# A change to a kernel

A Trainium2 kernel in raw Bass. Each change is traced through the code before it is run; then its result is given, and at the end why.

## The inputs

From the reference program:

~~~python
D_MODEL = 1024
BATCH = 1
SEQ = 256
DEPTH = 2
GRID_W = 64
CTX_LEN = 256
D_MIX = D_MODEL
CONF_W = D_MIX // 4
SCONV_W = D_MIX // 4
LRU_W = D_MIX // 2
MIX_HEAD_DIM = 64
MIX_HEADS = D_MIX // MIX_HEAD_DIM
CONF_K = 31
SCONV_K = 3
LRU_CONV_K = 4
CONF_PAD = ((CONF_K - 1) // 2, (CONF_K - 1) // 2)
SCONV_PAD = ((SCONV_K - 1) // 2, (SCONV_K - 1) // 2)
LRU_PAD = (LRU_CONV_K // 2, LRU_CONV_K - 1 - LRU_CONV_K // 2)
LRU_HEAD_DIM = 64
LRU_HEADS = LRU_W // LRU_HEAD_DIM
LRU_C = 8.0
D_FF = ((8 * D_MODEL // 3 + 127) // 128) * 128
N_EXPERTS = 8
TOP_K = 2
N_DENSE = (DEPTH + 1) // 2
N_MOE = DEPTH // 2
EPS = 1e-6
SPLITS = (CONF_W, 2 * CONF_W, 2 * CONF_W + SCONV_W, 2 * CONF_W + 2 * SCONV_W,
          2 * CONF_W + 3 * SCONV_W, 2 * CONF_W + 3 * SCONV_W + LRU_W)
W_IN_COLS = 2 * CONF_W + 3 * SCONV_W + 2 * LRU_W
C_X_START = SPLITS[4]
C_X_END = SPLITS[5]
kernel_name = 'hybrid_conformer_shortconv_rglru_moe_dit'
~~~

The reference program's inputs, by name, type and shape:

~~~text
x: float32 [1, 256, 1024]
c: float32 [1, 1024]
ctx: float32 [1, 256, 1024]
c_ctx: float32 [1024]
w_mod: float32 [2, 1024, 6144]
b_mod: float32 [2, 6144]
g_norm1: float32 [2, 1024]
g_norm2: float32 [2, 1024]
w_in: float32 [2, 1024, 2304]
conf_w: float32 [2, 31, 256]
conf_b: float32 [2, 256]
conf_ln_g: float32 [2, 256]
conf_ln_b: float32 [2, 256]
sconv_w: float32 [2, 3, 256]
lru_conv_w: float32 [2, 4, 512]
lru_conv_b: float32 [2, 512]
lru_wa: float32 [2, 2, 8, 64, 64]
lru_ba: float32 [2, 2, 512]
lru_wx: float32 [2, 2, 8, 64, 64]
lru_bx: float32 [2, 2, 512]
lru_lam: float32 [2, 2, 512]
g_mix: float32 [2, 1024]
w_out: float32 [2, 1024, 1024]
ffn_w1: float32 [1, 1024, 2816]
ffn_w3: float32 [1, 1024, 2816]
ffn_w2: float32 [1, 2816, 1024]
router_w: float32 [1, 1024, 8]
router_b: float32 [1, 8]
moe_w1: float32 [1, 8, 1024, 2816]
moe_w3: float32 [1, 8, 1024, 2816]
moe_w2: float32 [1, 8, 2816, 1024]
g_final: float32 [1024]
~~~

## The kernel

This version passes the check below. Parts that the changes do not touch are left out, as marked.

~~~python
import concourse.bass as bass
from concourse import mybir
from contextlib import ExitStack
F32 = mybir.dt.float32
F32R = mybir.dt.float32r
I32 = mybir.dt.int32
U32 = mybir.dt.uint32
ALU = mybir.AluOpType
ACT = mybir.ActivationFunctionType
AXX = mybir.AxisListType.X
P = 128
D = 1024
KD = D // P
NC = 256
NX = 256
T = NC + NX
# ... lines 17 to 19 left out
KF = DFF // P
# ... lines 21 to 34 left out
HEADS = D // 64
# ... lines 36 to 40 left out
SPL = 3
WIN_ORDER = [0, 1, 4, 3, 2, 5, 6, 7, 8]
NWIN, NWOUT = 9, 4
UP, DOWN = 2 * KF // 2, KF // 2
PER_EXPERT = UP + DOWN
GROUPS = 4
MOD_W = 32
MOD_K = 4
START_MODS = [(0, 0), (0, 1)]
MIX_MODS = {0: ([(0, 2), (0, 3)], [(0, 4), (0, 5)]), 1: ([(1, 2), (1, 3)], [(1, 4), (1, 5)])}
NORM_MODS = [(1, 0), (1, 1)]
RING = 3
E_SLOT = [j % RING for j in range(PER_EXPERT)]
# ... lines 54 to 84 left out
    for name, rows in parts:
# ... lines 86 to 89 left out
TABLES, COLS = [], 0
# ... lines 91 to 113 left out
            self.marks[name] = self.n
        return 1
SPLIT = [("w_in", 0, c) for c in WIN_ORDER] + [("w_out", 0, c) for c in range(NWOUT)]
for _g in range(2):
# ... lines 118 to 123 stand in the diff
    if c == ("w_out", 0, NWOUT - 1):
        return [(l, q, kq) for l, q in NORM_MODS for kq in range(MOD_K)]
    return []
def schedule():
    chunks = [("mod", l, q, kq) for l, q in START_MODS for kq in range(MOD_K)] + SPLIT[:SPL]
    for n, c in enumerate(SPLIT):
        chunks += SPLIT[n + SPL:n + SPL + 1]
        chunks += [("mod",) + m for m in mods_after(c)]
# ... lines 132 to 136 left out
def program(nc, a, out, known, marks):
    def at(*name):
        return known[name] if known else 1
    ctx = ExitStack()
    with ctx:
# ... lines 142 to 151 left out
        ident = sb("ident", [P, P])
        ones_d = sb("ones_d", [P, P])
        ones_h = sb("ones_h", [P, KD, HEADS])
        eps = sb("eps", [P, 1])
        idle = sb("idle", [P, 1])
# ... lines 157 to 173 left out
        sq = sb("sq", [P, 2, T])
        hid_s = nc.alloc_sbuf_tensor_at("hid_s", [P, 512], F32, offset=cursor[0])
        lt = nc.alloc_sbuf_tensor_at("lt", [P, 4, 16], F32, offset=cursor[0])
        rs = sb("rs", [P, T])
        area = cursor[0]
        h_hi = sb("h_hi", [P, KD, T], F32R)
# ... lines 180 to 211 left out
        y_hi = sb("y_hi", [P, D], F32R)
        y_lo = sb("y_lo", [P, D], F32R)
# ... lines 214 to 252 left out
        before = sb("before", [P, P])
# ... lines 254 to 271 left out
        bank = [ctx.enter_context(nc.psum_tensor(f"bank{i}", [P, 512], F32)) for i in range(8)]
        MOD, STAT = bank[6], bank[7]
        pe_done, act_done, dve_done, pool_done = sem("pe_done"), sem("act_done"), sem("dve_done"), sem("pool_done")
# ... lines 275 to 290 left out
        def free_name(c):
            return ("lo", ORD[c]) if c in ORD else ("used",) + c
        def free_sem(c):
            return dve_done if c in ORD else pe_done
        lo = [0, NC]
        streams = [(0, 1), (1,)]
        def tok(s):
            return slice(s * NC, (s + 1) * NC)
# ... lines 299 to 304 stand in the diff
            v = vp[:, t, NC + 2 * CONF_PAD:].rearrange("p (r w) -> p r w", r=ROWS)
            return v[:, :, k:k + GRID]
        def padded_v(t, s, k):
# ... lines 308 to 313 left out
        def weights(c):
# ... lines 315 to 320 left out
            if c[0] == "w_out":
                return a["w_out"][l].rearrange("(k p) c -> p k c", p=P)[:, :, 256 * c[2]:256 * c[2] + 256]
            if c[0] == "down":
                w = a["ffn_w2"][0].rearrange("(k p) c -> p k c", p=P)
                return w[:, KG * l:KG * l + KG, P * c[2]:P * c[2] + P]
            raise ValueError(c)
        pe_n, act_n, dve_n, pool_n = (Count(marks) for _ in range(4))
        fpe_n, fact_n, fdve_n = (Count(marks) for _ in range(3))
# ... lines 329 to 334 stand in the diff
                       (1, 0): (6, 1), (1, 1): (7, 0), (1, 2): (4, 0), (1, 3): (4, 1), (1, 4): (5, 0),
                       (1, 5): (5, 1)}[l, q]
            return bank[b][:, 256 * half:256 * half + 256]
        def mod_slot(l, q):
            return (6 * l + q) % 2
        def evacuated(c):
            if c[0] == "w_in" and c[2] != 3:
                return act_done, at("evac", ORD[c])
# ... lines 343 to 357 left out
        def y_low(i8, l, ts, dve, V):
            dve.wait_ge(act_done, at("y_hi", l, i8))
            V.scalar_tensor_tensor(h_lo[:, i8, ts], y[:, i8, ts], colv("g_mix", 8 * l + i8),
                                   h_hi[:, i8, ts].bitcast(F32), ALU.mult, ALU.subtract)\
                .then_inc(dve_done, dve_n("y_lo", l, i8))
        block = ctx.enter_context(nc.Block())
        @block.sync
        def _(sp):
            def load(c):
# ... lines 367 to 370 left out
                if c[0] == "up":
                    dst = slot.rearrange("p (k w c) -> p k w c", k=KD, w=2)
                    f = P * (KG * c[1] + c[2])
                    for w, name in enumerate(("ffn_w1", "ffn_w3")):
                        src = a[name][0].rearrange("(k p) c -> p k c", p=P)[:, :, f:f + P]
                        sp.dma_start(dst[:, :, w, :], src).then_inc(raw_in[n % RAW], 16)
                else:
                    k = {"mod": 2, "down": KG}.get(c[0], KD)
                    dst = slot[:, 0:width(c)].rearrange("p (k c) -> p k c", k=k)
                    sp.dma_start(dst, weights(c)).then_inc(raw_in[n % RAW], 16)
            def gate_weights(l):
                for w, name in enumerate(("lru_wa", "lru_wx")):
                    for d in range(2):
                        src = a[name][l, d].rearrange("(t u) i j -> u i t j", u=2)
# ... lines 385 to 391 left out
            first = MOD_K * len(START_MODS)
# ... lines 393 to 401 left out
            def expert_chunk(e, j, slot, landed):
                if j < UP:
                    m, k0, nk, c0, nc_ = UPC[j]
                    src = a[("moe_w1", "moe_w3")[m]][0].rearrange("e (k p) c -> (e k) p c", p=P)
                    src = src[bass.ds(e * KD + k0, nk), :, c0:c0 + nc_]
                    sp.dma_start(slot.rearrange("p (k c) -> p k c", k=nk), src.rearrange("k p c -> p k c"))\
                      .then_inc(landed[E_SLOT[j]], 16)
                else:
                    src = a["moe_w2"][0].rearrange("e (k p) c -> (e k) p c", p=P)
                    src = src[bass.ds(e * KF + 2 * (j - UP), 2), :, :]
# ... lines 412 to 414 left out
            last = {E_SLOT[j]: j for j in range(PER_EXPERT)}
# ... lines 416 to 559 left out
        def _(pe):
            def mm(dst, lhsT, rhs, first, last):
                return nc.tensor.matmul(dst, lhsT, rhs, start=first, stop=last)
# ... lines 563 to 566 left out
            def tables(n):
                _, rows, _ = TABLES[n]
# ... lines 569 to 582 left out
            def columns(l, q):
                pe.wait_ge(dve_done, at("mod_row", l, q))
                if (l, q) == START_MODS[0]:
                    pe.wait_ge(pool_done, at("fold"))
                for t in range(2):
                    o = 96 * l + 16 * q + 8 * t
                    i = mm(MOD[:, o:o + 8], mrow[:, mod_slot(l, q), P * t:P * t + P], fold[:, :], True, True)
                i.then_inc(pe_done, pe_n("mod_col", l, q))
            def modulation(l, q):
                rows = mod_rows(l, q)
                for kq in range(MOD_K):
                    c = ("mod", l, q, kq)
                    slot = POS[c] % RAW
                    pe.wait_ge(raw_in[slot], arrived[c])
                    for kk in range(2):
                        for g in range(GROUPS):
                            o = D * kk + 256 * g
                            i = mm(rows[MOD_W * g:MOD_W * g + MOD_W, :], cc[:, 2 * kq + kk, :], raw[:, slot, o:o + 256],
                                   kq == kk == 0, kq == MOD_K - 1 and kk == 1)
                    i.then_inc(pe_done, pe_n("used", *c))
            def mean_square(l, w, ts, blocks):
                for d in blocks:
                    pe.wait_ge(act_done, at("sq", l, w, d))
                    for g in range(GROUPS):
                        tokens, cols = quarter(ts, g)
                        i = mm(STAT[32 * g:32 * g + 32, cols], ones_d[:, 0:32], sq[:, d % 2, tokens], d == 0, d == KD - 1)
                    i.then_inc(pe_done, pe_n("ms", l, w, d))
            def broadcast(dst, ts, done, count, *name):
                for g in range(GROUPS):
                    tokens, cols = quarter(ts, g)
                    i = mm(dst[:, tokens], ident[:, 32 * g:32 * g + 1].to_broadcast([P, P]), rs[:, cols], True, True)
                i.then_inc(done, count(*name))
            def inverse_root(l, w, ts):
                pe.wait_ge(dve_done, at("r", l, w))
                broadcast(STAT, ts, pe_done, pe_n, "rs", l, w)
            def take(c):
                s = ORD[c]
                pe.wait_ge(dve_done, at("lo", s))
# ... lines 621 to 636 stand in the diff
                    pe.wait_ge(act_done, at("cc"))
                    pe.wait_ge(dve_done, at("xT", "in", KD - 1))
                    modulation(*START_MODS[0])
                    pe.wait_ge(dve_done, at("PT_early"))
                    mean_square(l, 1, slice(0, T), range(KD))
                    inverse_root(l, 1, slice(0, T))
                    modulation(*START_MODS[1])
# ... lines 644 to 648 left out
                for n, c in enumerate(WIN_ORDER):
                    project(("w_in", l, c), slice(0, T) if c in (5, 6) else ts, ("h_lo", l, 1) if n == 0 else None)
                    if l == n == 0:
                        pe.wait_ge(table_in, 16 * sum(len(parts) for parts, _, _ in TABLES[1:]))
# ... lines 653 to 655 left out
                        i.then_inc(pe_done, pe_n("tables"))
                pe.wait_ge(gate_in, 8 * 16 * (l + 1))
                for q in range(8):
# ... lines 659 to 663 left out
                    else:
                        pe.wait_ge(act_done, at("gate_read", l, q - 2))
                    for w in range(2):
                        i = mm(bank[2 * (q % 2) + w][:, :], G[:, 8 * d + 4 * w + t, :], xc[:, t, :], True, True)
                    i.then_inc(pe_done, pe_n("gate", l, q))
                    if q == 3:
# ... lines 670 to 721 stand in the diff
                inverse_root(l, 2, ts)
                if l == 1:
                    break
                for g in range(2):
                    for i11 in range(KG):
# ... lines 727 to 735 left out
                        i.then_inc(pe_done, pe_n("mm", ORD[c]))
# ... lines 737 to 777 left out
            def gather(name, part, b):
                src = (ht_hi, ht_lo)[part]
# ... lines 780 to 784 left out
            def back(d0, done, count, name, x=False, s=False):
                for d in range(d0, d0 + 4):
                    dst = bank[BACK[d // 2]][:, 256 * (d % 2):256 * (d % 2) + 256]
# ... lines 788 to 823 left out
            def turn_bank_free(j, de, ae, sd, sa, top, s):
# ... lines 825 to 828 left out
                _, kind, n = max(u for u in users if u[0] < j)
# ... lines 830 to 904 left out
            def expert(turn_no, top=False, s=True):
# ... lines 906 to 936 left out
                def down(j):
# ... lines 938 to 943 left out
                    for kk in range(2):
                        k = 2 * (j - UP) + kk
                        for half in range(2):
                            cols = slice(D * kk + 512 * half, D * kk + 512 * half + 512)
# ... lines 948 to 1027 left out
            for d in range(KD):
                pe.wait_ge(fin_dve, at("fin_sq", d))
                for g in range(GROUPS):
                    tokens, cols = quarter(slice(0, NX), g)
# ... lines 1032 to 1042 left out
        def _(act):
            def hi(s):
                if s >= len(SPLIT):
                    return
                c = SPLIT[s]
                n = width(c)
                act.wait_ge(raw_in[POS[c] % RAW], arrived[c])
                if s >= SPL:
                    act.wait_ge(pe_done, at("mm", s - SPL))
                nc.scalar.activation(w_hi[:, s % SPL, 0:n], raw[:, POS[c] % RAW, 0:n], ACT.Copy)\
                    .then_inc(act_done, act_n("hi", s))
            def squares(l, w, ts, ready, blocks):
                for d in blocks:
                    act.wait_ge(dve_done, at("xT", *ready, d))
                    if d >= 2:
                        act.wait_ge(pe_done, at("ms", l, w, d - 2))
                    nc.scalar.activation(sq[:, d % 2, ts], xT[:, d, ts], ACT.Square)\
                        .then_inc(act_done, act_n("sq", l, w, d))
            def root(l, w, ts):
                act.wait_ge(pe_done, at("ms", l, w, KD - 1))
                _, cols = quarter(ts, 0)
                nc.scalar.activation(rs[:, cols], STAT[:, cols], ACT.Sqrt, bias=eps[:, :])\
                    .then_inc(act_done, act_n("sd", l, w))
            def h_high(l, w, which, dst, name):
                for d in range(KD):
                    act.wait_ge(dve_done, at("t", l, w, d))
                    for s in which:
                        shift = modT[:, l, 8 * (0 if w == 1 else 3) + d, s:s + 1]
                        ap = dst[:, d, tok(s)] if name == "h_hi" else dst[:, d, :]
                        i = nc.scalar.activation(ap, tb[:, d % 2, tok(s)], ACT.Identity, bias=shift)
                        if s != which[-1]:
                            i.then_inc(act_done, act_n())
# ... lines 1075 to 1080 stand in the diff
                    dims = " ".join(f"a{i}" for i in range(len(src.shape)))
                    flat = src.rearrange(f"{dims} -> ({dims})") if len(src.shape) > 1 else src
                    act.dma_start(rows_sb[row:row + rows, n, :], flat.rearrange("(r c) -> r c", c=P))\
                       .then_inc(table_in if n else early_in, 16)
            act.wait_ge(dve_done, at("PT_early"))
            act.wait_ge(pool_done, at("cc_zero"))
# ... lines 1087 to 1095 stand in the diff
                squares(l, 1, slice(0, T), ("in",) if l == 0 else ("down", 1), range(KD) if l == 0 else [KD - 1])
                root(l, 1, slice(0, T))
                if l == 0:
                    hi(0)
                h_high(l, 1, (0, 1), h_hi, "h_hi")
                for n, c in enumerate(WIN_ORDER):
                    s = ORD[("w_in", l, c)]
                    b = bank[2 * (s % 3):2 * (s % 3) + 2]
                    if (l, n) == (0, 1):
                        act.wait_ge(dve_done, at("lam_abs"))
                        nc.scalar.activation(lt[:, 0, :], lt[:, 0, :], ACT.Exp, scale=-1.0)\
                            .then_inc(act_done, act_n("lam_exp"))
                    act.wait_ge(pe_done, at("mm", s))
                    hi(s + SPL)
                    for t in range(2):
                        last = ("evac", s) if t else ()
# ... lines 1112 to 1131 left out
                        i.then_inc(act_done, act_n(*last))
                def gates(d, t):
# ... lines 1134 to 1137 left out
                    else:
                        act.wait_ge(pe_done, at("mm", ORD[("w_in", l, WIN_ORDER[-1])]))
                    b = bank[2 * (q % 2):2 * (q % 2) + 2]
                    nc.scalar.activation(lr[:, t, :], b[0][:, :], ACT.Tanh, scale=0.5,
                                         bias=colv("lru_ba", 8 * l + q)).then_inc(act_done, act_n())
                    nc.scalar.activation(li[:, t, :], b[1][:, :], ACT.Tanh, scale=0.5,
                                         bias=colv("lru_bx", 8 * l + q)).then_inc(act_done, act_n("gate_read", l, q))
                    act.wait_ge(act_done, act_n.n - 1)
                    k = 8 * l + q
                    nc.scalar.activation(la[:, t, :], lr[:, t, :], ACT.Exp, scale=cln[:, k:k + 1],
                                         bias=cln[:, k:k + 1]).then_inc(act_done, act_n())
                    nc.scalar.activation(lr[:, t, :], lr[:, t, :], ACT.Tanh, scale=clp[:, k:k + 1],
# ... lines 1150 to 1159 stand in the diff
                            .then_inc(act_done, act_n("mult", l, 4 * d + t))
# ... lines 1161 to 1199 stand in the diff
                    break
                h_high(l, 2, (0, 1), h_hi, "h_hi")
                for g in range(2):
                    for i11 in range(KG):
                        s = ORD[("up", g, i11)]
# ... lines 1205 to 1207 left out
                        nc.scalar.activation(tb[:, i11 % 2, :], bank[2 * (s % 3)][:, :], ACT.Silu)\
                            .then_inc(act_done, act_n("silu", g, i11))
                        act.wait_ge(dve_done, at("hid", g, i11))
                        nc.scalar.activation(f_hi[:, i11, :], sq[:, i11 % 2, :], ACT.Copy)\
                            .then_inc(act_done, act_n("f_hi", g, i11))
                        hi(s + SPL)
# ... lines 1214 to 1224 stand in the diff
                for half in range(2):
                    nc.scalar.activation(ht_hi[:, t, 512 * half:512 * half + 512], bank[2 * t + half][:, :], ACT.Copy)\
                        .then_inc(act_done, act_n("ht_hi", t, half))
            act.wait_ge(dve_done, at("gap"))
            nc.scalar.activation(pr[:, :, 1], pr[:, :, 0], ACT.Exp).then_inc(act_done, act_n("gap_exp"))
            Kp, Kd, Ka = (at("per_expert", x) for x in ("pe", "dve", "act"))
            def e_hi(j, shift, level, name):
                act.wait_ge(exp_in[E_SLOT[j]], e_arrived[j] + level)
                if name != "first_hi":
                    act.wait_ge(pe_done, at("e_mm", (j - SPL) % PER_EXPERT) + shift)
                nc.scalar.activation(w_hi[:, j % SPL, :], raw[:, E_SLOT[j], :], ACT.Copy)\
                    .then_inc(act_done, act_n(name, j))
            def gathered(shift, which, part, name, b):
                act.wait_ge(pe_done, at(which, part) + shift)
                dst = (hc_hi, hc_lo)[part]
                for half in range(2):
                    nc.scalar.activation(dst[:, 4 * half:4 * half + 4, :],
                                         bank[b + half][:, :].rearrange("p (k c) -> p k c", c=CAP), ACT.Copy)\
                        .then_inc(act_done, act_n(*(((name if part else name + "_hi"),) if half else ())))
# ... lines 1244 to 1282 left out
            def expert(turn_no, top=False, s=True):
# ... lines 1284 to 1292 left out
                for j in range(PER_EXPERT):
                    n = j + SPL
                    act.wait_ge(pe_done, at("e_mm", j) + pp)
                    if j == PER_EXPERT - 1:
                        act.wait_ge(dve_done, at("e_slot_w") + de)
                        for half in range(2):
                            nc.scalar.activation(y_hi[:, 512 * half:512 * half + 512], bank[2 + half][:, :], ACT.Copy,
                                                 scale=slot_w[:, :]).then_inc(act_done, act_n("e_y_hi", half))
# ... lines 1301 to 1342 left out
            _, cols = quarter(slice(0, NX), 0)
# ... lines 1344 to 1350 left out
        def _(dve):
# ... lines 1352 to 1354 left out
            def low(s):
                if s >= len(SPLIT):
                    return
                n = width(SPLIT[s])
                dve.wait_ge(act_done, at("hi", s))
                V.tensor_tensor(w_lo[:, s % SPL, 0:n], raw[:, POS[SPLIT[s]] % RAW, 0:n],
                                w_hi[:, s % SPL, 0:n].bitcast(F32), ALU.subtract).then_inc(dve_done, dve_n("lo", s))
            def inverse_rms(l, w):
                ts = slice(lo[l] if w == 2 else 0, T)
                dve.wait_ge(act_done, at("sd", l, w))
                _, cols = quarter(ts, 0)
                V.reciprocal(rs[:, cols], rs[:, cols]).then_inc(dve_done, dve_n("r", l, w))
            def normed(l, w, which, low_part):
                def t_of(d):
                    if d >= 2:
                        dve.wait_ge(act_done, at("h_hi", l, w, d - 2) if low_part else at("h", d - 2))
# ... lines 1371 to 1376 left out
                def lo_of(d):
                    dve.wait_ge(act_done, at("h_hi", l, w, d))
# ... lines 1379 to 1384 left out
                dve.wait_ge(pe_done, at("rs", l, w))
                t_of(0)
                for d in range(KD):
                    if d + 1 < KD:
                        t_of(d + 1)
                    if (l, w, d) == (0, 1, 0):
                        low(0)
                    if low_part:
# ... lines 1393 to 1398 stand in the diff
                    dve.wait_ge(pe_done, at("mod_col", (i - 2) // 6, (i - 2) % 6))
                dve.wait_ge(pe_done, at("used", "mod", l, q, MOD_K - 1))
                V.tensor_copy(mrow[:, mod_slot(l, q), :], mod_rows(l, q)).then_inc(dve_done, dve_n("mod_row", l, q))
# ... lines 1402 to 1416 left out
            def to_columns(n):
                _, rows, col = TABLES[n]
# ... lines 1419 to 1449 left out
            def halved():
# ... lines 1451 to 1455 left out
                for name, n in (("conf_w", 124), ("lru_ba", 16), ("lru_bx", 16)):
                    V.tensor_scalar(colv(name, 0, n), colv(name, 0, n), 0.5, None, ALU.mult).then_inc(dve_done, dve_n())
# ... lines 1458 to 1462 left out
            for l in range(2):
# ... lines 1464 to 1470 left out
                def conf_taps(n):
                    for k in [next(taps, None) for _ in range(n)]:
                        if k is None:
                            return
                        for t in range(2):
                            w = colv("conf_w", 62 * l + 2 * k + t)
                            for s in st:
                                out_v, in_v = grid(y[:, t, tok(s)], s), padded_v(t, s, k)
                                own(2 * len(st) - 1)
                                if k == 0:
                                    i = V.tensor_scalar(out_v, in_v, w, colv("conf_b", 2 * l + t), ALU.mult, ALU.add)
# ... lines 1482 to 1487 stand in the diff
                    b = bank[2 * (s0 % 3):2 * (s0 % 3) + 2]
                    dve.wait_ge(pe_done, at("mm", s0))
                    low(s0 + SPL)
# ... lines 1491 to 1499 left out
                    if c == 1:
                        dve.wait_ge(pool_done, at("padded", l))
                        dve.wait_ge(act_done, at("evac", s0))
                        for t in range(2):
                            for s in st:
                                V.scalar_tensor_tensor(padded_v(t, s, CONF_PAD) if s else vp[:, t, CONF_PAD:CONF_PAD + NC],
                                                       grid(sq[:, t, tok(s)], s), 1.0, grid(tb[:, t, tok(s)], s),
                                                       ALU.add, ALU.mult).then_inc(dve_done, dve_n())
# ... lines 1508 to 1511 left out
                    elif c == 3:
                        dve.wait_ge(act_done, at("evac", ORD[("w_in", l, 4)]))
# ... lines 1514 to 1520 left out
                    elif c == 5:
# ... lines 1522 to 1533 left out
                        dve.wait_ge(act_done, at("evac", ORD[("w_in", l, 2)]))
                        V.tensor_tensor(y[:, 2:4, ts], y[:, 2:4, ts], sx[:, :, ts], ALU.mult)\
                            .then_inc(dve_done, dve_n("sx_read", l))
                    elif c == 6:
                        dve.wait_ge(act_done, at("evac", s0))
# ... lines 1539 to 1550 left out
                for d in range(2):
                    for t in range(4):
                        q = 4 * d + t
                        dve.wait_ge(act_done, at("a2", l, q))
                        V.scalar_tensor_tensor(lm[:, t, :], lm[:, t, :], 1.0, lr[:, t, :], ALU.add, ALU.mult)\
                            .then_inc(dve_done, dve_n())
                        V.scalar_tensor_tensor(li[:, t, :], li[:, t, :], 1.0, xc[:, t, :], ALU.add, ALU.mult)\
                            .then_inc(dve_done, dve_n())
                        own(1)
                        V.tensor_scalar(lm[:, t, :], lm[:, t, :], 0.0, None, ALU.max)\
# ... lines 1561 to 1584 stand in the diff
                                                 li[:, t, tok(s)][:, ::-1], lr[:, t, 0:1] if s else 0.0,
                                                 ALU.mult, ALU.add).then_inc(dve_done, dve_n())
                            own()
                        V.tensor_tensor(y[:, 4 + t, ts], y[:, 4 + t, ts], lr[:, t, ts], ALU.add)\
                            .then_inc(dve_done, dve_n())
                        own()
                        g_v = cxp[:, t, lo[l] // NC:2, 2:2 + 256]
                        y_v = y[:, 4 + t, ts].rearrange("p (s w) -> p s w", w=256)
                        if t == 0:
# ... lines 1594 to 1614 stand in the diff
                amplitude(l, 2)
                for c in range(NWOUT):
                    s0 = ORD[("w_out", l, c)]
                    dve.wait_ge(pe_done, at("mm", s0))
                    for t in range(2):
                        d = 2 * c + t
                        for s in st:
                            i = V.scalar_tensor_tensor(xT[:, d, tok(s)], bank[2 * (s0 % 3) + t][:, tok(s)],
# ... lines 1623 to 1629 stand in the diff
                inverse_rms(0, 2)
                normed(0, 2, (0, 1), True)
                for g in range(2):
                    for i11 in range(KG):
                        s0 = ORD[("up", g, i11)]
# ... lines 1635 to 1643 left out
                        if (g, i11) == (0, 0):
                            for m in NORM_MODS:
                                mod_row(*m)
                    for d in range(KD):
                        s0 = ORD[("down", g, d)]
                        dve.wait_ge(pe_done, at("mm", s0))
                        for s in range(2):
                            i = V.scalar_tensor_tensor(xT[:, d, tok(s)], bank[2 * (s0 % 3)][:, tok(s)],
# ... lines 1652 to 1658 stand in the diff
            dve.wait_ge(pe_done, at("logits"))
            V.tensor_copy(lg[:, :, :], MOD[:, LOGIT:LOGIT + 2 * NE].rearrange("p (t e) -> p t e", t=2))\
                .then_inc(dve_done, dve_n())
            own()
# ... lines 1663 to 1676 left out
            V.tensor_tensor(mask[:, :, :], oh[:, 0, :, :], oh[:, 1, :, :], ALU.add).then_inc(dve_done, dve_n("mask"))
            dve.wait_ge(act_done, at("gap_exp"))
            V.tensor_scalar(pr[:, :, 2], pr[:, :, 1], 1.0, None, ALU.add).then_inc(dve_done, dve_n())
            own()
            V.reciprocal(pr[:, :, 2], pr[:, :, 2]).then_inc(dve_done, dve_n())
# ... lines 1682 to 1711 left out
            for t in range(2):
                for half in range(2):
                    cols = slice(512 * half, 512 * half + 512)
# ... lines 1715 to 1930 left out
~~~

## The check

Each version is built for the chip and then run in the instruction-level simulator with its race detector on. The run must end, and the outputs must be finite and agree with the reference within bounds. A version can fail by a data race, a semaphore race, a deadlock, NaN or inf, wrong values, a read of memory that it has not written, or a refusal by the build. The simulator fills memory that was never written with NaN and refuses most reads of bytes that still belong to an earlier tile.

## Change 1, to the kernel above

~~~diff
--- before.py
+++ after.py
@@ -118,6 +118,8 @@
     SPLIT += [("up", _g, i) for i in range(KG)] + [("down", _g, d) for d in range(KD)]
 SPLIT += [("w_in", 1, c) for c in WIN_ORDER] + [("w_out", 1, c) for c in range(NWOUT)]
 ORD = {c: n for n, c in enumerate(SPLIT)}
+NORM_SPLIT = {(0, 2): ORD[("w_out", 0, NWOUT - 1)], (1, 1): ORD[("down", 1, KD - 1)]}
+LATE_SPLIT = set(NORM_SPLIT.values())
 def mods_after(c):
     if c[0] == "w_in" and c[2] == WIN_ORDER[-1]:
         return [(l, q, kq) for batch in MIX_MODS[c[1]] for l, q in batch for kq in range(MOD_K)]
@@ -299,6 +301,9 @@
         def quarter(ts, g):
             n = (ts.stop - ts.start) // GROUPS
             return slice(ts.start + n * g, ts.start + n * g + n), slice(0, n)
+        def head_cols(ts, part):
+            n = (ts.stop - ts.start) // GROUPS
+            return slice(P * part, P * part + n)
         def colv(name, i, n=1):
             return PT[:, COL[name] + i:COL[name] + i + n]
         def vp_x(t, k):
@@ -329,6 +334,8 @@
         xpe_n, xact_n, xdve_n = (Count(marks) for _ in range(3))
         spe_n, sact_n, sdve_n = (Count(marks) for _ in range(3))
         LOGIT, RANK = 256, 288
+        HEAD_SUM = bank[6][:, 256:512]
+        HEAD_BANK = (2, 3, 4, 5, 4, 5, 7, 4)
         BACK = (5, 6, 2, 3)
         def mod_rows(l, q):
             b, half = {(0, 0): (4, 0), (0, 1): (5, 0), (0, 2): (4, 0), (0, 3): (4, 1), (0, 4): (5, 0), (0, 5): (5, 1),
@@ -621,16 +628,38 @@
                 if s >= 3:
                     pe.wait_ge(*evacuated(SPLIT[s - 3]))
                 return (w_hi[:, s % SPL, :], w_lo[:, s % SPL, :]), bank[2 * (s % 3):2 * (s % 3) + 2]
-            def project(c, ts, ready):
+            def project(c, ts, ready, ks=range(KD)):
                 w, banks = take(c)
-                for k in range(KD):
+                for k in ks:
                     if ready:
                         pe.wait_ge(dve_done, at(*ready, k))
                     for t in range(2):
                         o = 256 * k + P * t
                         i = split_mm(banks[t][:, ts], (w[0][:, o:o + P], w[1][:, o:o + P]),
                                      (h_hi[:, k, ts], h_lo[:, k, ts]), k == 0, k == KD - 1)
-                i.then_inc(pe_done, pe_n("mm", ORD[c]))
+                if ks[-1] == KD - 1:
+                    i.then_inc(pe_done, pe_n("mm", ORD[c]))
+            def head_sums(l, ts, dst, blocks):
+                for i8 in blocks:
+                    pe.wait_ge(act_done, at("head_sq", l, i8))
+                    first, last = i8 in (2, 4), i8 in (1, KD - 1)
+                    for g in range(GROUPS):
+                        tokens, cols = quarter(ts, g)
+                        if first:
+                            i = mm(dst[32 * g:32 * g + 32, cols],
+                                   ones_h[:, i8:i8 + 2, :].rearrange("p k h -> p (k h)"), sq[:, i8 % 2, tokens], True, False)
+                        else:
+                            i = mm(dst[32 * g:32 * g + HEADS, cols], ones_h[:, i8, :], sq[:, i8 % 2, tokens], False, last)
+                    i.then_inc(pe_done, pe_n("head_ms", l, i8))
+            def head_factor(l, ts, i8):
+                cols = head_cols(ts, i8 // 4)
+                for g in range(GROUPS):
+                    tokens, _ = quarter(ts, g)
+                    for h in range(2):
+                        c = 32 * g + 2 * i8 + h
+                        i = mm(bank[HEAD_BANK[i8]][64 * h:64 * h + 64, tokens],
+                               ident[:, c:c + 1].to_broadcast([P, 64]), rs[:, cols], True, True)
+                i.then_inc(pe_done, pe_n("head_f", l, i8))
             for l in range(2):
                 ts = slice(lo[l], T)
                 if l == 0:
@@ -670,52 +699,54 @@
                         pe.wait_ge(*evacuated(("w_in", l, WIN_ORDER[-1])))
                         for m in MIX_MODS[l][0]:
                             modulation(*m)
+                        head_sums(l, ts, HEAD_SUM, (2, 3))
                         pe.wait_ge(dve_done, at("conf_u", l))
                         for v in range(2):
                             i = mm(STAT[:, ts], ones_d[:, :], y[:, v, ts], v == 0, v == 1)
                         i.then_inc(pe_done, pe_n("conf_mean", l))
-                for m in MIX_MODS[l][0]:
-                    columns(*m)
-                pe.wait_ge(dve_done, at("conf_c", l, 1))
-                for v in range(2):
-                    pe.wait_ge(act_done, at("conf_sq", l, v))
-                    for g in range(GROUPS):
-                        tokens, cols = quarter(ts, g)
-                        i = mm(STAT[32 * g:32 * g + 32, cols], ones_d[:, 0:32], sq[:, v, tokens], v == 0, v == 1)
-                i.then_inc(pe_done, pe_n("conf_var", l))
-                modulation(*MIX_MODS[l][1][0])
-                pe.wait_ge(dve_done, at("conf_r", l))
-                broadcast(STAT, ts, pe_done, pe_n, "conf_rs", l)
-                modulation(*MIX_MODS[l][1][1])
-                for i8 in range(KD):
-                    pe.wait_ge(act_done, at("head_sq", l, i8))
-                    if i8 == 0:
-                        pe.wait_ge(dve_done, at("conf_n", l, 1))
-                    for g in range(GROUPS):
-                        tokens, cols = quarter(ts, g)
-                        i = mm(STAT[32 * g:32 * g + HEADS, cols], ones_h[:, i8, :], sq[:, i8 % 2, tokens],
-                               i8 == 0, i8 == KD - 1)
-                    i.then_inc(pe_done, pe_n("head_ms", l, i8))
+                    if q == 5:
+                        pe.wait_ge(dve_done, at("conf_c", l, 1))
+                        for v in range(2):
+                            pe.wait_ge(act_done, at("conf_sq", l, v))
+                            for g in range(GROUPS):
+                                tokens, cols = quarter(ts, g)
+                                i = mm(STAT[32 * g:32 * g + 32, cols], ones_d[:, 0:32], sq[:, v, tokens], v == 0, v == 1)
+                        i.then_inc(pe_done, pe_n("conf_var", l))
+                        for m in MIX_MODS[l][0]:
+                            columns(*m)
+                    if q == 6:
+                        pe.wait_ge(dve_done, at("conf_r", l))
+                        broadcast(STAT, ts, pe_done, pe_n, "conf_rs", l)
+                for m in MIX_MODS[l][1]:
+                    modulation(*m)
+                head_sums(l, ts, HEAD_SUM, (0, 1))
+                pe.wait_ge(dve_done, at("conf_n", l, 1))
+                head_sums(l, ts, STAT, (4, 5))
+                pe.wait_ge(dve_done, at("head_r", l, 0))
+                pe.wait_ge(act_done, at("gate_read", l, 7))
+                for i8 in range(4):
+                    if i8 in (2, 3):
+                        pe.wait_ge(dve_done, at("mod_row", *MIX_MODS[l][i8 - 2][1]))
+                    head_factor(l, ts, i8)
                 for m in MIX_MODS[l][1]:
                     columns(*m)
-                pe.wait_ge(dve_done, at("head_r", l))
-                pe.wait_ge(act_done, at("gate_read", l, 7))
-                for i8 in range(KD):
-                    if i8 >= 4:
-                        pe.wait_ge(dve_done, at("y_n", l, i8 - 4))
-                    for g in range(GROUPS):
-                        tokens, cols = quarter(ts, g)
-                        for h in range(2):
-                            c = 32 * g + 2 * i8 + h
-                            i = mm(bank[2 + i8 % 4][64 * h:64 * h + 64, tokens], ident[:, c:c + 1].to_broadcast([P, 64]),
-                                   rs[:, cols], True, True)
-                    i.then_inc(pe_done, pe_n("head_f", l, i8))
-                for c in range(NWOUT):
-                    project(("w_out", l, c), ts, ("y_lo", l) if c == 0 else None)
-                    if c == 0:
-                        pe.wait_ge(act_done, at("head_sd", l))
-                    else:
-                        mean_square(l, 2, ts, (2 * c - 2, 2 * c - 1))
+                head_sums(l, ts, STAT, (6, 7))
+                for k in range(4):
+                    project(("w_out", l, 0), ts, ("y_lo", l), [k])
+                    if k == 0:
+                        pe.wait_ge(dve_done, at("head_r", l, 1))
+                        pe.wait_ge(dve_done, at("y_n", l, 3))
+                        for i8 in (4, 5, 6):
+                            head_factor(l, ts, i8)
+                pe.wait_ge(dve_done, at("y_n", l, 4))
+                head_factor(l, ts, 7)
+                project(("w_out", l, 1), ts, ("y_lo", l), range(4))
+                project(("w_out", l, 0), ts, ("y_lo", l), range(4, KD))
+                project(("w_out", l, 1), ts, ("y_lo", l), range(4, KD))
+                for c in range(1, NWOUT):
+                    if c > 1:
+                        project(("w_out", l, c), ts, ("y_lo", l))
+                    mean_square(l, 2, ts, (2 * c - 2, 2 * c - 1))
                 if l == 0:
                     modulation(*NORM_MODS[0])
                 mean_square(l, 2, ts, (KD - 2, KD - 1))
@@ -1075,6 +1106,8 @@
                     i.then_inc(act_done, act_n(*((name, l, w, d) if name == "h_hi" else (name, d))))
                     if (l, w) == (0, 1) and d in (1, 4):
                         hi(1 + d // 4)
+                    if d == 1 and (l, w) in NORM_SPLIT:
+                        hi(NORM_SPLIT[l, w] + SPL)
             for n, (parts, _, _) in enumerate(TABLES):
                 for name, row, rows in parts:
                     src = a[name]
@@ -1087,9 +1120,9 @@
             for s, name in enumerate(("c_ctx", "c")):
                 i = nc.scalar.activation(cc[:, :, s], colv(name, 0, KD), ACT.Silu)
                 i.then_inc(act_done, act_n(*(("cc",) if s else ())))
-            def root_table():
+            def root_table(function=ACT.Sqrt):
                 act.wait_ge(act_done, act_n.n)
-                nc.scalar.activation(idle[:, :], eps[:, :], ACT.Sqrt).then_inc(act_done, act_n())
+                nc.scalar.activation(idle[:, :], eps[:, :], function).then_inc(act_done, act_n())
             root_table()
             for l in range(2):
                 ts = slice(lo[l], T)
@@ -1150,10 +1183,28 @@
                                          bias=clp[:, k:k + 1]).then_inc(act_done, act_n())
                     act.wait_ge(act_done, act_n.n - 1)
                     nc.scalar.activation(lm[:, t, :], la[:, t, :], ACT.Square).then_inc(act_done, act_n("a2", l, q))
+                def head_square(i8, *ready):
+                    act.wait_ge(dve_done, at(*ready))
+                    if i8 not in (2, 3):
+                        act.wait_ge(pe_done, at("head_ms", l, {0: 2, 1: 3, 4: 0, 5: 1, 6: 4, 7: 5}[i8]))
+                    nc.scalar.activation(sq[:, i8 % 2, ts], y[:, i8, ts], ACT.Square)\
+                        .then_inc(act_done, act_n("head_sq", l, i8))
+                def head_root(part, src):
+                    act.wait_ge(pe_done, at("head_ms", l, (1, KD - 1)[part]))
+                    _, cols = quarter(ts, 0)
+                    nc.scalar.activation(rs[:, head_cols(ts, part)], src[:, cols], ACT.Sqrt, bias=eps[:, :])\
+                        .then_inc(act_done, act_n("head_sd", l, part))
+                def head_out(i8):
+                    act.wait_ge(dve_done, at("y_n", l, i8))
+                    nc.scalar.activation(h_hi[:, i8, ts], y[:, i8, ts], ACT.Copy, scale=colv("g_mix", 8 * l + i8))\
+                        .then_inc(act_done, act_n("y_hi", l, i8))
                 act.wait_ge(dve_done, at("clp"))
                 for d in range(2):
                     for t in range(4):
                         gates(d, t)
+                    if d == 0:
+                        for i8 in (2, 3):
+                            head_square(i8, "sx_read", l)
                     for t in range(4):
                         act.wait_ge(dve_done, at("m", l, 4 * d + t))
                         nc.scalar.activation(lm[:, t, :], lm[:, t, :], ACT.Sqrt, scale=0.25)\
@@ -1161,39 +1212,36 @@
                     if d == 0:
                         for t in range(2):
                             act.wait_ge(dve_done, at("conf_c", l, t))
+                            act.wait_ge(pe_done, at("head_ms", l, 2 + t))
                             nc.scalar.activation(sq[:, t, ts], y[:, t, ts], ACT.Square)\
                                 .then_inc(act_done, act_n("conf_sq", l, t))
-                act.wait_ge(pe_done, at("conf_var", l))
-                _, cols = quarter(ts, 0)
-                nc.scalar.activation(rs[:, cols], STAT[:, cols], ACT.Sqrt, bias=eps[:, :], scale=D / 256)\
-                    .then_inc(act_done, act_n("conf_sd", l))
+                        act.wait_ge(pe_done, at("conf_var", l))
+                        _, cols = quarter(ts, 0)
+                        nc.scalar.activation(rs[:, cols], STAT[:, cols], ACT.Sqrt, bias=eps[:, :], scale=D / 256)\
+                            .then_inc(act_done, act_n("conf_sd", l))
+                        root_table(ACT.Tanh)
                 for t in range(2):
                     act.wait_ge(dve_done, at("conf_n", l, t))
                     nc.scalar.activation(y[:, t, ts], y[:, t, ts], ACT.Silu, scale=colv("conf_ln_g", 2 * l + t),
                                          bias=colv("conf_ln_b", 2 * l + t)).then_inc(act_done, act_n("conf_y", l, t))
                 root_table()
-                def head_out(i8):
-                    act.wait_ge(dve_done, at("y_n", l, i8))
-                    nc.scalar.activation(h_hi[:, i8, ts], y[:, i8, ts], ACT.Copy, scale=colv("g_mix", 8 * l + i8))\
-                        .then_inc(act_done, act_n("y_hi", l, i8))
                 act.wait_ge(act_done, act_n.n)
-                for i8 in range(KD):
-                    act.wait_ge(dve_done, at("y", l, max(i8 - 4, 0)))
-                    if i8 >= 2:
-                        act.wait_ge(pe_done, at("head_ms", l, i8 - 2))
-                    nc.scalar.activation(sq[:, i8 % 2, ts], y[:, i8, ts], ACT.Square)\
-                        .then_inc(act_done, act_n("head_sq", l, i8))
-                act.wait_ge(pe_done, at("head_ms", l, KD - 1))
-                nc.scalar.activation(rs[:, cols], STAT[:, cols], ACT.Sqrt, bias=eps[:, :])\
-                    .then_inc(act_done, act_n("head_sd", l))
-                for i8 in range(KD):
+                for t in range(2):
+                    head_square(t, "conf_n", l, t)
+                head_root(0, HEAD_SUM)
+                for t in range(4):
+                    head_square(4 + t, "y", l, t)
+                head_out(0)
+                head_root(1, STAT)
+                for i8 in range(1, KD):
                     head_out(i8)
                 for c in range(NWOUT):
+                    if c:
+                        squares(l, 2, ts, ("w_out", l), (2 * c - 2, 2 * c - 1))
                     s = ORD[("w_out", l, c)]
                     act.wait_ge(pe_done, at("mm", s))
-                    hi(s + SPL)
-                    if c:
-                        squares(l, 2, ts, ("w_out", l), (2 * c - 2, 2 * c - 1))
+                    if s not in LATE_SPLIT:
+                        hi(s + SPL)
                 squares(l, 2, ts, ("w_out", l), (KD - 2, KD - 1))
                 root(l, 2, ts)
                 if l == 1:
@@ -1214,11 +1262,12 @@
                     if g == 1:
                         root_table()
                     for d in range(KD):
+                        if g == 1 and d:
+                            squares(1, 1, slice(0, T), ("down", 1), [d - 1])
                         s = ORD[("down", g, d)]
                         act.wait_ge(pe_done, at("mm", s))
-                        hi(s + SPL)
-                        if g == 1 and d:
-                            squares(1, 1, slice(0, T), ("down", 1), [d - 1])
+                        if s not in LATE_SPLIT:
+                            hi(s + SPL)
             h_high(1, 2, (1,), hT, "h")
             for t in range(2):
                 act.wait_ge(pe_done, at("ht", t))
@@ -1393,6 +1442,8 @@
                         lo_of(d)
                     if (l, w) == (0, 1) and d in (3, 6):
                         low(d // 3)
+                    if d == 2 and (l, w) in NORM_SPLIT:
+                        low(NORM_SPLIT[l, w] + SPL)
             def mod_row(l, q):
                 i = 6 * l + q
                 if i >= 2:
@@ -1482,6 +1533,14 @@
                                 else:
                                     i = V.scalar_tensor_tensor(out_v, in_v, w, out_v, ALU.mult, ALU.add)
                                 i.then_inc(dve_done, dve_n(*(("conf_u", l) if (k, t, s) == (CONF_K - 1, 1, 1) else ())))
+                def head_inverse(part):
+                    cols = head_cols(ts, part)
+                    dve.wait_ge(act_done, at("head_sd", l, part))
+                    V.reciprocal(rs[:, cols], rs[:, cols]).then_inc(dve_done, dve_n("head_r", l, part))
+                def head_normed(i8):
+                    dve.wait_ge(pe_done, at("head_f", l, i8))
+                    V.tensor_tensor(y[:, i8, ts], y[:, i8, ts], bank[HEAD_BANK[i8]][:, ts], ALU.mult)\
+                        .then_inc(dve_done, dve_n("y_n", l, i8))
                 taps = iter(range(CONF_K))
                 for n, c in enumerate(WIN_ORDER):
                     s0 = ORD[("w_in", l, c)]
@@ -1561,24 +1620,30 @@
                             .then_inc(dve_done, dve_n("m", l, q))
                         if d == 0 and t < 3:
                             conf_taps(2 + 2 * l if t < 2 else CONF_K)
+                        if (d, t) == (1, 0):
+                            dve.wait_ge(pe_done, at("conf_rs", l))
+                            for v in range(2):
+                                V.scalar_tensor_tensor(y[:, v, ts], y[:, v, ts], 1.0, STAT[:, ts], ALU.mult, ALU.mult)\
+                                    .then_inc(dve_done, dve_n("conf_n", l, v))
                     if d == 0:
-                        dve.wait_ge(pe_done, at("conf_mean", l))
-                        for t in range(2):
-                            V.scalar_tensor_tensor(y[:, t, ts], STAT[:, ts], -D / 256, y[:, t, ts], ALU.mult, ALU.add)\
-                                .then_inc(dve_done, dve_n("conf_c", l, t))
                         for m in MIX_MODS[l][0]:
                             mod_row(*m)
                     for t in range(4):
-                        if (d, t) == (1, 2):
-                            dve.wait_ge(act_done, at("conf_sd", l))
-                            _, cols = quarter(ts, 0)
-                            V.reciprocal(rs[:, cols], rs[:, cols]).then_inc(dve_done, dve_n("conf_r", l))
                         dve.wait_ge(act_done, at("mult", l, 4 * d + t))
                         V.tensor_tensor(li[:, t, :], lm[:, t, :], li[:, t, :], ALU.mult).then_inc(dve_done, dve_n())
                         own()
                         if d == 0:
                             V.tensor_tensor_scan(y[:, 4 + t, :], la[:, t, :], li[:, t, :], 0.0, ALU.mult, ALU.add)\
                                 .then_inc(dve_done, dve_n("scan", l, 0, t))
+                            if t == 0:
+                                dve.wait_ge(pe_done, at("conf_mean", l))
+                                for v in range(2):
+                                    V.scalar_tensor_tensor(y[:, v, ts], STAT[:, ts], -D / 256, y[:, v, ts], ALU.mult, ALU.add)\
+                                        .then_inc(dve_done, dve_n("conf_c", l, v))
+                            if t == 2:
+                                dve.wait_ge(act_done, at("conf_sd", l))
+                                _, cols = quarter(ts, 0)
+                                V.reciprocal(rs[:, cols], rs[:, cols]).then_inc(dve_done, dve_n("conf_r", l))
                             continue
                         for s in range(2):
                             V.tensor_tensor_scan(lr[:, t, tok(s)][:, ::-1], la[:, t, tok(s)][:, ::-1],
@@ -1594,21 +1659,21 @@
                             dve.wait_ge(act_done, at("evac", ORD[("w_in", l, 8)]))
                         V.tensor_tensor(y_v, y_v, g_v, ALU.mult)\
                             .then_inc(dve_done, dve_n("y", l, t))
-                        if t == 2:
-                            dve.wait_ge(pe_done, at("conf_rs", l))
-                            for v in range(2):
-                                V.scalar_tensor_tensor(y[:, v, ts], y[:, v, ts], 1.0, STAT[:, ts], ALU.mult, ALU.mult)\
-                                    .then_inc(dve_done, dve_n("conf_n", l, v))
-                dve.wait_ge(pe_done, at("used", "mod", *MIX_MODS[l][1][1], MOD_K - 1))
-                for m in MIX_MODS[l][1]:
-                    mod_row(*m)
-                dve.wait_ge(act_done, at("head_sd", l))
-                V.reciprocal(rs[:, cols], rs[:, cols]).then_inc(dve_done, dve_n("head_r", l))
-                for i8 in range(KD):
-                    dve.wait_ge(pe_done, at("head_f", l, i8))
-                    V.tensor_tensor(y[:, i8, ts], y[:, i8, ts], bank[2 + i8 % 4][:, ts], ALU.mult)\
-                        .then_inc(dve_done, dve_n("y_n", l, i8))
+                        if t == 1:
+                            dve.wait_ge(pe_done, at("used", "mod", *MIX_MODS[l][1][1], MOD_K - 1))
+                            for m in MIX_MODS[l][1]:
+                                mod_row(*m)
+                            head_inverse(0)
+                for i8 in range(4):
+                    head_normed(i8)
                     if i8 >= 1:
+                        y_low(i8 - 1, l, ts, dve, V)
+                    if i8 == 1:
+                        head_inverse(1)
+                y_low(3, l, ts, dve, V)
+                for i8 in range(4, KD):
+                    head_normed(i8)
+                    if i8 >= 5:
                         y_low(i8 - 1, l, ts, dve, V)
                 y_low(KD - 1, l, ts, dve, V)
                 modulated(l, 2, 6)
@@ -1623,7 +1688,8 @@
                                                        modT[:, l, 16 + d, s:s + 1], xT[:, d, tok(s)],
                                                        ALU.mult, ALU.add)
                             i.then_inc(dve_done, dve_n(*(("xT", "w_out", l, d) if s == 1 else ())))
-                    low(s0 + SPL)
+                    if s0 not in LATE_SPLIT:
+                        low(s0 + SPL)
                 own()
                 if l == 1:
                     break
@@ -1652,7 +1718,8 @@
                                                        modT[:, 0, 40 + d, s:s + 1], xT[:, d, tok(s)],
                                                        ALU.mult, ALU.add)
                             i.then_inc(dve_done, dve_n(*(("xT", "down", g, d) if s == 1 else ())))
-                        low(s0 + SPL)
+                        if s0 not in LATE_SPLIT:
+                            low(s0 + SPL)
                 own()
             inverse_rms(1, 2)
             normed(1, 2, (1,), False)
~~~

### Trace

1. The diff, in order.
- `NORM_SPLIT`/`LATE_SPLIT`: two chunks whose follow-on `hi`/`low` move into `h_high`/`normed`.
- `head_cols`: columns `P*part : P*part+n` of `rs`.
- `HEAD_SUM = bank[6][:, 256:512]` and `HEAD_BANK`. Bank 6 is also `MOD`.
- PE: `project` gains `ks`; `head_sums` and `head_factor` are new. The conf variance, conf broadcast and the columns of `MIX_MODS[l][0]` move into q == 5 and 6. Head sums split into pairs (2,3), (0,1), (4,5), (6,7).
- ACT: `root_table(function)`, `head_square`, `head_root` and `head_out`; `conf_sq`/`conf_sd` move into d == 0; `squares` goes ahead of the `mm` wait.
- DVE: `head_inverse` and `head_normed`; `conf_c`, `conf_r`, `conf_n` and the mod rows move earlier.

2. Late chunks. `("w_out",0,3)` is ORD 12, so `hi(15)` is issued in `h_high(0,2)` at d = 1. Could `low(15)` in `normed` at d = 2 wait on something ACT cannot reach? DVE calls `lo_of` for `h_hi` up to d = 2 beforehand, and ACT issues `hi(15)` right after `h_hi` 1. The `hi` itself waits for `mm` 12, already met before the norm. The other entry, ORD 50 to chunk 53, follows the same form. It closes.

3. Conf chain around q = 5. PE waits `conf_c(l,1)`. DVE produces it after `scan` t = 0, which needs `mult(l,0)`. ACT issues that after gates 0..3 and `head_square` 2 and 3, whose only wait is `sx_read`. `conf_c` also needs `conf_mean`, which PE issues at q = 3 after head sums 2 and 3. Then `conf_sq` needs `conf_c` plus `head_ms` 2/3, `conf_var` needs `conf_sq`, and `conf_sd` needs `conf_var`; DVE's `conf_r` at t = 2 needs `conf_sd`. ACT has no wait on t = 2 in that path. PE at q = 6 first needs `gate_read` 4, whose gate was issued at q = 4. No cycle appears.

4. `rs` and STAT reuse. STAT holds the mean, then the variance (PE waited for `conf_c`), then the broadcast (PE waited for `conf_r`, after ACT's read). The (4,5) sums in STAT start after `conf_n(l,1)`, DVE's last read. `rs[:,0:n]` is rewritten by `head_root(0)` after `conf_n`, which follows the broadcast's read. Part 1 sits at 128:256 for l = 0 (n = 128) and 128:192 for l = 1, inside `rs` of 512. Closed.

5. Factor banks. Heads 0..3 use banks 2,3,4,5. Banks 2 and 3 wait for `gate_read` 7; banks 4 and 5 wait for the second mod row of each batch, (0,3) and (0,5). Head 4 reuses bank 4 after `y_n` 3, head 5 bank 5, and head 6 takes bank 7 after `head_r(l,1)`, so after ACT's STAT read. Head 7 waits for `y_n` 4. Output chunk 0 is ORD 9 or 60 and uses banks 0,1; chunk 1 uses 2,3, already read by `y_n` 0/1; chunk 2 uses 4,5 after `y_lo` 7. No unordered pair is seen.

6. `sq` slots. On PE, `head_square(0)` waits only for `head_ms` 2, but `conf_sq` also used slot 0. ACT has already waited for `conf_var`, the reader. Slots 4..7 wait for `head_ms` 0,1,4,5. Closed.

7. Deadlock at the first output chunk. PE waits `y_lo(l,0)`; DVE issues it after `head_normed(1)` and needs `y_hi` 0, which ACT issues after head squares 4..7. Square 6 needs `head_ms` 4, issued before the factors. PE then needs `head_r(l,1)`, from DVE after `y_low(0)`, needing `head_ms` 7, which PE issued before the projection. It closes.

8. The accumulation in `HEAD_SUM`. Two lines define the group:
`first, last = i8 in (2, 4), i8 in (1, KD - 1)` and the two calls `head_sums(l, ts, HEAD_SUM, (2, 3))` at q = 3, `head_sums(l, ts, HEAD_SUM, (0, 1))` after the loop. Thus i8 = 2 has start True, and 3, 0, 1 have start False. For l = 0 the bytes are bank 6 columns 256:384, and 32 partitions per group on the first matmul.

Does another start True land in bank 6 while this group is open? At q = 5:
`for m in MIX_MODS[l][0]: columns(*m)`
and `columns` runs `mm(MOD[:, o:o + 8], mrow[...P * t:P * t + P], fold, True, True)`. For (0,2), o = 32 and 40; for (0,3), 48 and 56. Different columns, but the same bank, with 128 output partitions, hence all four quadrants.

The Trainium skill's PSUM page says a first matmul clears the written bits, not the data, over the whole 2 KiB bank on every quadrant it writes, and that a later matmul without the flag overwrites where the bit is clear. Disjoint columns do not protect an open group.

9. Consequence by hand, l = 0, g = 0. After q = 3, partitions 0..15 of columns 256:384 hold the sums of heads 4..7 (rows 4 to 7, since `head_factor` reads row `2*i8+h`) and zero elsewhere. Four matmul calls per `columns` pair clear the bits. `head_sums` i8 = 0 then writes `HEADS` = 16 rows with start False: the bits are clear, so rows 0..15 are replaced by block 0's sums, with rows 4..7 taking what `ones_h[:, 0, :]` contributes to them. `ones_h`'s fill is left out; the factor's row choice implies each block feeds only its own two rows, so rows 4..7 become 0. i8 = 1 sets the bit-set rows by adding, giving rows 2,3.

10. Does anything restore the lost sums? `head_root(0, HEAD_SUM)` takes `Sqrt` with bias `eps`; rows 4..7 give sqrt(eps), finite. `head_inverse(0)` inverts it, about 1000 for EPS 1e-6. `head_factor` for i8 = 2 and 3 broadcasts those rows into banks 4 and 5, and `head_normed` multiplies `y[:, 2]` and `y[:, 3]`, the short-conv heads. No other sum of blocks 2 and 3 is taken. The values are finite, but normalised by the wrong number in both layers; they reach `w_out` and the residual. The STAT group (4..7) is not affected: only `MOD` is written between its halves.

11. Weighing. Waits, banks and slots in the printed lines close; the order on PE is fixed, so the clearing at q = 5 happens on every schedule. The later columns of `MIX_MODS[l][1]` come after the group has been read and do no harm. The forecast is a run that ends with finite but wrong outputs, because the head sums of blocks 2 and 3 are overwritten in bank 6.

Verdict before the run: it gives wrong values (chance of passing: 8 in 100).

### Result

The version failed with a data race.

~~~text
PsumBankConflict: PSUM bank conflict (core 0): DVE READ(bank4) and the earlier PE WRITE(bank4) both use PSUM bank 4, partitions 0-31, and nothing orders them: the earlier instruction is PE instruction #641 and engine DVE is only synchronized with PE instructions through #612.
Prior Instruction I-3066 :  PE Matmult out=[dt.float32@bank4_set+256:[[512, 32], [1, 256]]] in=[dt.float32@raw_64_set+5120:[[10240, 128], [1, 256]], dt.float32@cc_55_set+224:[[256, 128], [1, 32]]] start_tensor_calc=False stop_tensor_calc=True tile_size=(128, 32) tile_position=(0, 0) 
Current Instruction I-12865 : DVE TensorCopy wait:S[pe_done]>=46 out=[dt.float32@mrow_59_set:[[512, 128], [1, 256]]] in=[dt.float32@bank4_set:[[512, 128], [1, 256]]]  update:S[dve_done]++1
~~~

## Trying a fix

PE #641 writes bank 4 at +256 from cc offset 224 = 32 * 7: `modulation` of `(l, 3)`, kq 3, kk 1, g 0, its 29th matmul. DVE's copy reads bank 4 from 0, rows of `(l, 2)`, synchronized through #612, the last matmul before `(l, 3)`. Moving `conf_c` behind `mod_row` removed the `conf_mean` wait that covered both modulations. DVE must await the second one's last `used` before either copy, as batch `[1]` does. Hidden behind it, step 8's fault: `columns` at q == 5 clears `HEAD_SUM`'s written bits. They belong before `head_sums` (2, 3); after (0, 1) they would meet ACT's bank 6 read, and waiting for `head_r` there would form a cycle through `mod_row`.

~~~diff
--- before.py
+++ after.py
@@ -700,4 +700,6 @@
                         for m in MIX_MODS[l][0]:
                             modulation(*m)
+                        for m in MIX_MODS[l][0]:
+                            columns(*m)
                         head_sums(l, ts, HEAD_SUM, (2, 3))
                         pe.wait_ge(dve_done, at("conf_u", l))
@@ -713,6 +715,4 @@
                                 i = mm(STAT[32 * g:32 * g + 32, cols], ones_d[:, 0:32], sq[:, v, tokens], v == 0, v == 1)
                         i.then_inc(pe_done, pe_n("conf_var", l))
-                        for m in MIX_MODS[l][0]:
-                            columns(*m)
                     if q == 6:
                         pe.wait_ge(dve_done, at("conf_r", l))
@@ -1627,4 +1627,5 @@
                                     .then_inc(dve_done, dve_n("conf_n", l, v))
                     if d == 0:
+                        dve.wait_ge(pe_done, at("used", "mod", *MIX_MODS[l][0][1], MOD_K - 1))
                         for m in MIX_MODS[l][0]:
                             mod_row(*m)
~~~

The new wait puts both bank 4 copies after every write of the pair, and no `columns` call now falls between the halves of `HEAD_SUM`. The new risk is a cycle at q == 3: PE waits for `mod_row`, which needs gates 0 to 3 and the two modulations, all issued earlier on PE, and no later PE work in the printed lines. A further conflict in left-out lines stays possible, but a pass is likelier. Chance of passing: 83 in 100.

The patched version passed the check.

The run confirms that the patched version, not run on a chip, passes. The added wait is a cure, since both copies of bank 4 now follow both modulations. The moved `columns` keep `HEAD_SUM`'s halves together, but no run tested that hunk alone, so step 8's fault remains unproven by a run. Given up is the place at q == 5: PE now waits for both mod rows before head sums (2, 3) and `conf_mean`.

## Why change 1 failed

The rule that decides the case comes from the message and from the Trainium skill's PSUM page: two engines may not use one bank and quadrant at once, even at disjoint columns. `mod_rows` gives both rows of a `MIX_MODS` batch one bank, so the first row's own `used` wait, which ends with its own last chunk, does not cover the second row's writes. Before the change, `conf_mean`, which PE issues after both modulations, protected these lines. A chip would be harmed when the two overlap: that page reports `PSUM_COLLISION` and mostly wrong reads.

The trace in hindsight. Step 1 wrote that `conf_c` "and the mod rows move earlier". Of the mod rows only the loop over `MIX_MODS[l][1]` does; the loop over `MIX_MODS[l][0]` stays in place, and `conf_c` moves later, below it. Step 1 also has `conf_sq` move into d == 0, where it already stood; only `conf_sd` moves there. No later step took up what the moved wait had covered. Step 3 met `conf_mean` only as a possible cycle, and step 5 looked at bank 4 only for the head factors and output chunk 2, ending "No unordered pair is seen". The printed `mod_rows` table and PE's order of `modulation` then `conf_mean` showed the gap.

Step 11's "Waits, banks and slots in the printed lines close" is therefore false. Its forecast of a run that ends, and the verdict of wrong values, missed the data race that the run reported. Step 10's "only `MOD` is written between its halves" also leaves out head factors 0 to 3 in banks 2 to 5, though STAT is untouched as it says.

The fault of steps 8 to 10, `columns` clearing the written bits of the open group in bank 6, is supported by the Trainium skill's PSUM page but was not shown by a run: the race stopped the first one. The patched version does not have it, because the `columns` of the first pair now come before the group opens at i8 = 2, and those of the second pair after it has been read.

To carry over. When a change moves a wait below code that it used to precede, list every earlier instruction of the other engine that the wait covered, and check each access in between against those that no remaining wait covers. In PSUM the unit is the bank and quadrant, so other columns of the bank count too, and so do reads against reads.
